# A change to a kernel

A Trainium2 kernel in raw Bass for eight cores. Each change is traced through the code before it is run; then its result is given, and at the end why.

## The inputs

From the reference program:

~~~python
D_MODEL = 2048
BATCH = 1
SEQ = 256
DEPTH = 1
GRID_W = 64
NA_HEADS = 16
NA_HEAD_DIM = 64
NA_WIDTH = NA_HEADS * NA_HEAD_DIM
NA_WIN_R = 8
NA_WIN_C = 16
GLA_HEADS = 4
GLA_DK = D_MODEL // (2 * GLA_HEADS)
GLA_DV = D_MODEL // GLA_HEADS
GLA_K = GLA_HEADS * GLA_DK
GLA_V = GLA_HEADS * GLA_DV
GLA_GATE_RANK = 16
GLA_TAU = 16.0
GLA_CHUNK = 64
PEER_HEADS = 8
PEER_NKEYS = 128
PEER_N = PEER_NKEYS * PEER_NKEYS
PEER_DKEY = 256
PEER_TOPK = 16
PEER_BLOCK = 128
PLE_DIM = 256
LN_EPS = 1e-5
DEEPNORM_ALPHA = (2.0 * DEPTH) ** 0.25
DEEPNORM_BETA = (8.0 * DEPTH) ** -0.25
IN_SPLITS = (NA_WIDTH, NA_WIDTH, NA_WIDTH, GLA_K, GLA_K, GLA_V, GLA_V, GLA_GATE_RANK, GLA_GATE_RANK, D_MODEL, D_MODEL)
IN_WIDTH = sum(IN_SPLITS)
IN_SPLIT_POINTS = tuple(int(c) for c in np.cumsum(IN_SPLITS)[:-1])
kernel_name = 'hybrid_natten_gla_peer_encoder'
_drawn_inputs = setup_inputs
def setup_inputs(seed: int = 0) -> dict:
    key = jax.random.key(seed)
    ks = jax.random.split(key, 25)
    def nrm(k, shape, scale):
        return jax.random.normal(k, shape, jnp.float32) * scale
    L, D = DEPTH, D_MODEL
    return {
        'x': nrm(ks[0], (BATCH, SEQ, D), 1.0),
        'p': nrm(ks[1], (L, BATCH, SEQ, PLE_DIM), 1.0),
        'ln_emb_g': 1.0 + nrm(ks[2], (D,), 0.02),
        'ln_emb_b': nrm(ks[3], (D,), 0.02),
        'w_in': nrm(ks[4], (L, D, IN_WIDTH), D ** -0.5),
        'b_in': nrm(ks[5], (L, IN_WIDTH), 0.01),
        'na_rpb': nrm(ks[6], (L, NA_HEADS, 2 * NA_WIN_R - 1, 2 * NA_WIN_C - 1), 0.1),
        'gla_gk_up_f': nrm(ks[7], (L, GLA_GATE_RANK, GLA_K), GLA_GATE_RANK ** -0.5),
        'gla_gk_bias_f': nrm(ks[8], (L, GLA_K), 0.01),
        'gla_gk_up_b': nrm(ks[9], (L, GLA_GATE_RANK, GLA_K), GLA_GATE_RANK ** -0.5),
        'gla_gk_bias_b': nrm(ks[10], (L, GLA_K), 0.01),
        'gla_norm_g': 1.0 + nrm(ks[11], (L, GLA_DV), 0.02),
        'w_proj_a': nrm(ks[12], (L, NA_WIDTH, D), NA_WIDTH ** -0.5),
        'w_proj_b': nrm(ks[13], (L, GLA_V, D), GLA_V ** -0.5),
        'w_out': nrm(ks[14], (L, D, D), DEEPNORM_BETA * D ** -0.5),
        'ln_a_g': 1.0 + nrm(ks[15], (L, D), 0.02),
        'ln_a_b': nrm(ks[16], (L, D), 0.02),
        'peer_wq': nrm(ks[17], (L, D, PEER_HEADS * PEER_DKEY), D ** -0.5),
        'peer_sub_keys': nrm(ks[18], (L, PEER_HEADS, 2, PEER_NKEYS, PEER_DKEY // 2), (PEER_DKEY // 2) ** -0.5),
        'peer_u': nrm(ks[19], (L, PEER_N, D), D ** -0.5),
        'peer_v': nrm(ks[20], (L, PEER_N, D), DEEPNORM_BETA),
        'w_ple': nrm(ks[21], (L, PLE_DIM, D), DEEPNORM_BETA * PLE_DIM ** -0.5),
        'w_ple_gate': nrm(ks[22], (L, D, D), D ** -0.5),
        'ln_b_g': 1.0 + nrm(ks[23], (L, D), 0.02),
        'ln_b_b': nrm(ks[24], (L, D), 0.02),
    }
def setup_inputs(seed=0):
    import zlib
    import numpy as np
    out = dict(_drawn_inputs(seed))
    spreads = {}
    factors = {'b_in': 2.969,
     'na_rpb': 2.956,
     'gla_gk_bias_f': 8.0,
     'gla_gk_bias_b': 8.0,
     'gla_norm_g': 3.68,
     'ln_b_g': 2.88,
     'ln_b_b': 2.837}
    for name, (base, spread) in spreads.items():
        noise = np.random.default_rng([zlib.crc32(name.encode()), seed]).standard_normal(out[name].shape)
        drawn = base * np.exp(spread * noise) if base else spread * noise
        out[name] = jnp.asarray(drawn.astype(out[name].dtype))
    for name, factor in factors.items():
        out[name] = (out[name] * factor).astype(out[name].dtype)
    return out
~~~

## The kernel

This version passes the check below. Parts that the changes do not touch are left out, as marked.

~~~python
from contextlib import ExitStack
import concourse.bass as bass
from concourse import mybir
CORES = 8
P = 128
D = 2048
T = 256
OWN = T // CORES
KC = D // P
FOLD = P // OWN
FW = D // FOLD
BLOCKS = T // P
# ... lines 13 to 15 left out
GLA_K = GLA_HEADS * DK
KB = GLA_K // P
PEER_HEADS, NKEYS, TOPK = 8, 128, 16
HP = 2 * PEER_HEADS
SLOTS = PEER_HEADS * TOPK * OWN // P
# ... lines 21 to 37 left out
RING = 9
# ... lines 39 to 43 left out
TILES_OF = {"gq": 8, "nq": 8, "gk": 8, "nk": 8, "nv": 8, "gg": KC, "ga": KC, "gb": KC, "gv": KC, "pa": NA_W // P,
# ... lines 45 to 48 left out
def _stream():
    lights = [(m, k) for m in SPREAD for k in range(TILES_OF[m])]
    heavies = [(m, k) for m in HEAVY for k in range(TILES_OF[m])]
    order, done, share = [], 0, 0
# ... lines 53 to 60 left out
STREAM = _stream()
AT = {tile: n for n, tile in enumerate(STREAM)}
DONE = {m: AT[m, n - 1] + 1 for m, n in TILES_OF.items()}
GATHERS = len(STREAM)
ROWS_RING = 6
# ... lines 66 to 71 stand in the diff
SHORT = (["gq_t", "nq_t", "att", "att_t", "h_own", "row_sums"] +
         [f"att_h{n}" for n in range(KC // 4)] +
         ["norm", "na_s0", "na_s1", "na_p0", "na_p1", "o_t", "na_out", "na_out_t", "m_t", "a_sum", "a_var", "h2_t"] +
         [f"rows{n}" for n in range(FOLD)] +
         ["pq_t", "key_scores", "b_sum", "b_var"])
SHORT_AT = {name: n for n, name in enumerate(SHORT)}
FOLDED = ["a_g", "a_b", "b_g", "b_b", "norm", "gg", "ga", "gb", "gv", "q"]
K_IDENT = 0
K_GROUP = K_IDENT + P
K_SAME = K_GROUP + P
K_TOKEN = K_SAME + P
# ... lines 83 to 89 stand in the diff
V_NV = V_NK + KB
V_RANK = V_NV + KB
V_COLS = V_RANK + 1
class Line:
    def __init__(self, eng, sem, nop=False):
        self.eng, self.sem, self.n, self.nop = eng, sem, 0, nop
    def step(self, ins):
        self.n += 1
        ins.then_inc(self.sem, 1)
        self.eng.wait_ge(self.sem, self.n)
        if self.nop:
            self.eng.nop(nofuse=True)
def encoder_layer(nc, x_in, consts, vectors, folded, na_bias, w_in, w_rank, decay_up,
                  w_proj_a, w_proj_b, w_out, p_t, w_ple, peer_wq, keys, w_ple_gate, peer_u, peer_v, out):
    F32, U32, BF16 = mybir.dt.float32, mybir.dt.uint32, mybir.dt.bfloat16
    ALU, ACT, AX = mybir.AluOpType, mybir.ActivationFunctionType, mybir.AxisListType
    with ExitStack() as ctx:
        def sb(name, cols, dt=F32):
            return ctx.enter_context(nc.sbuf_tensor(name, [P, cols], dt))
        def sem(name):
            return ctx.enter_context(nc.semaphore(name))
        ring = sb("weight_ring", RING * TILE)
        const = sb("constants", K_COLS)
# ... lines 113 to 116 left out
        logs = sb("decay_logs", 2 * BLOCKS * GLA_K)
# ... lines 118 to 134 left out
        tmp = sb("folded_tmp", FW)
        cur = sb("folded_sum", FW)
        h2 = sb("h2_own", FW)
        rest = sb("residual2", FW)
        t_a = sb("transposed_a", FW)
        t_b = sb("transposed_b", FW)
# ... lines 141 to 147 stand in the diff
        ln_shift = sb("norm_shift", 1)
        small = sb("small", 32)
# ... lines 150 to 158 stand in the diff
        pair_p = sb("pair_pos", 2 * TOPK, U32)
        ranks = sb("pair_ranks", 4 * TOPK, U32)
        logs_abs = decay[:, 0:2 * BLOCKS * GLA_K]
        att_h = decay[:, 0:KC * P]
        na_v = logs[:, 0:NA_W + FAR_V]
# ... lines 164 to 166 left out
        rows = xn[:, D:2 * D]
# ... lines 168 to 178 left out
        row_of = decay[:, 0:D].bitcast(BF16)
        col_of = logs[:, 0:D].bitcast(BF16)
# ... lines 181 to 190 stand in the diff
        ident = const[:, K_IDENT:K_IDENT + P]
        same = const[:, K_SAME:K_SAME + P]
        group = const[:, K_GROUP:K_GROUP + P]
# ... lines 194 to 200 stand in the diff
            return m.unsqueeze(2).to_broadcast([P, BLOCKS, GLA_HEADS, OWN])
        def near_of(k):
            return logs[:, k * P:(k + 1) * P]
# ... lines 204 to 210 left out
        def folded_table(name, a=0, b=FW):
            n = FOLDED.index(name)
            return 32 * (n % 4), n // 4 * FW + a, n // 4 * FW + b
        def column(at):
            return vec[:, at:at + 1]
        def slot(pos, a=0, b=TILE, p0=0, p1=P):
# ... lines 217 to 223 stand in the diff
            return homes[rows_place(n)][:, a:b]
        def rows_count(n):
            return sum(rows_place(i) == rows_place(n) for i in range(n + 1))
        landed = [sem(f"tile_landed_{n}") for n in range(RING)]
        gathered = [sem(f"rows_gathered_{n}") for n in range(V_RING)]
        x_landed = [sem(f"x_landed_{n}") for n in range(2 * BLOCKS)]
        ident_landed, fold_landed, tables_landed, own_landed, keys_landed = (sem(n) for n in (
            "ident_landed", "folded_landed", "tables_landed", "own_landed", "keys_landed"))
        tile_used, hidden_done, rows_used = sem("tile_used"), sem("hidden_done"), sem("rows_used")
        consts_set = sem("consts_set")
        dve_line, act_line, top_line = sem("dve_line"), sem("act_line"), sem("top_line")
        emb_var, emb_std, emb_shift = sem("emb_var"), sem("emb_std"), sem("emb_shift")
        normed = [sem("normed_0"), sem("normed_1")]
        turned, feat_act, feat_dve = sem("x_turned"), sem("features_act"), sem("features_dve")
        rank_taken, z_min, z_abs = (sem(n) for n in ("rank_taken", "z_min", "z_abs"))
        log_done, logs_ready, decayed = sem("log_done"), sem("logs_ready"), sem("decayed")
        logs_scanned, exponents_ready, decay_taken = sem("logs_scanned"), sem("exponents_ready"), sem("decay_taken")
        same_run_set, near_ready = sem("same_run_set"), sem("near_ready")
        short_done = sem("short_done")
        short_taken = [sem("short_taken_6"), sem("short_taken_7")]
        light_taken = [sem("light_taken_4"), sem("light_taken_5")]
        heavy_act, heavy_dve = sem("all_tokens_taken_act"), sem("all_tokens_taken_dve")
        att_ready, sums_ready, shift_ready = sem("att_ready"), sem("row_sums_ready"), sem("att_shift_ready")
        gg_sig, a_sig, b_sig, rms_done = (sem(n) for n in ("gla_gate_sig", "sig_a_ready", "sig_b_ready", "rms_done"))
        na_max, na_exp, na_probs = sem("na_max"), sem("na_exp"), sem("na_probs")
        gains_done = sem("gains_done")
        merged, ln_square, h2_ready, out_ready = (sem(n) for n in (
            "merged", "ln_square", "h2_ready", "out_ready"))
        ple_sig, rest_ready, gates_shifted, gates_exp = (sem(n) for n in (
            "ple_sig", "residual2_ready", "gates_shifted", "gates_exp"))
        experts_ready, gelu_done, weights_ready = sem("experts_ready"), sem("gelu_done"), sem("expert_weights_ready")
        picks_coded, counted, held_ready, held_turned = (sem(n) for n in (
            "picks_coded", "experts_counted", "experts_held", "held_turned"))
        held_taken, picks_turned, picks_taken, ranked = (sem(n) for n in (
# ... lines 258 to 265 stand in the diff
        def wait_short(eng, name):
            eng.wait_ge(short_done, SHORT_AT[name] + 1)
        def wait_short_taken(eng, name):
            n = SHORT_AT[name]
            eng.wait_ge(short_taken[n % 2], n // 2 + 1)
        def wait_light_taken(eng, m):
            n = LIGHT_AT[m]
            eng.wait_ge(light_taken[n % 2], n // 2 + 1)
# ... lines 274 to 282 left out
        def _(sp):
# ... lines 284 to 292 left out
            for tt in range(BLOCKS):
                for half in range(2):
                    a = tt * D + half * (D // 2)
                    sp.dma_start(xn[:, a:a + D // 2],
                                 x_in[2 * tt + half]).then_inc(x_landed[2 * tt + half], 16)
            sp.dma_start(const[:, 0:K_SAME], consts[:, 0:K_SAME]).then_inc(ident_landed, 16)
            sp.dma_start(vec[:], vectors).then_inc(ident_landed, 16)
            for r in range(4):
                sp.dma_start(fold[32 * r:32 * r + FOLD, :], folded[r]).then_inc(fold_landed, 16)
            for pos, (m, k) in enumerate(STREAM):
                if (m, k) == ("up", 0):
                    sp.dma_start(const[:, K_SAME:K_COLS], consts[:, K_SAME:K_COLS]).then_inc(tables_landed, 16)
                if pos >= RING:
                    sp.wait_ge(tile_used, pos - RING + 1)
                dst, src = source(m, k)
                sp.dma_start(dst, src).then_inc(landed[pos % RING], 16)
            sp.wait_ge(out_ready, 1)
            sp.dma_start(out, tmp[:]).then_inc(out_stored, 16)
            sp.wait_ge(out_stored, 16)
        @block.gpsimd
        def _(pool):
            pool.wait_ge(tile_used, AT["gk", 0])
# ... lines 315 to 321 left out
                pool.tensor_copy(near_of(k).rearrange("p (r c) -> p r c", c=OWN), h[:, :, 0:OWN]).then_inc(near_ready, 1)
                pool.tensor_copy(far_of(k).rearrange("p (r c) -> p r c", c=NEAR_COLS - OWN), h[:, :, OWN:NEAR_COLS]).then_inc(near_ready, 1)
# ... lines 324 to 360 stand in the diff
                return pe.matmul(dst, lhs, rhs, start=start, stop=stop, skip_group_check=True)
            def spread(dst, name, a=0, b=FW, stop=True):
                p, a, b = folded_table(name, a, b)
                return mm(dst, group[p:p + FOLD, :], fold[p:p + FOLD, a:b], True, stop)
            def arrive(pos):
                pe.wait_ge(landed[pos % RING], 16 * (pos // RING + 1))
# ... lines 367 to 378 left out
            def low_rank():
# ... lines 380 to 385 left out
                ins.then_inc(tile_used, 1)
            def expand(d):
# ... lines 388 to 397 left out
                ins.then_inc(tile_used, 1)
            def own_columns(c):
                return lambda k: h_t[:, k * T:k * T + OWN]
            def blocks_of(t):
                return lambda c: lambda k: t[:, k % 4 * P + k // 4 * OWN:k % 4 * P + (k // 4 + 1) * OWN]
# ... lines 403 to 559 left out
                wait_short_taken(pe, "na_out")
                turn("na_out_t", nq, 2)
            def final_gains():
# ... lines 563 to 569 stand in the diff
                return t[:, a + n * P:a + (n + 1) * P]
            def count_experts():
                pe.wait_ge(picks_coded, 1)
                for t in range(OWN):
# ... lines 574 to 579 stand in the diff
                    for t in range(4):
                        ins = mm(bank(1 + n % 3, t * P, (t + 1) * P), by_token(row_of, 4 * n + t), ident_b, True, True)
                    ins.then_inc(picks_turned, 1)
            def rank_experts():
                pe.wait_ge(held_ready, 1)
                mm(bank(0, P, 2 * P), held, ident_b, True, True).then_inc(held_turned, 1)
                pe.wait_ge(held_taken, 1)
                mm(bank(0, 2 * P, 3 * P), held_t, above, True, False)
                mm(bank(0, 2 * P, 3 * P), above, total, False, True).then_inc(ranked, 1)
            def look_up():
                pe.wait_ge(ranks_split, 1)
                pe.wait_ge(picks_taken, OWN // 4)
                for n in range(OWN // 4):
                    if n >= 3:
                        pe.wait_ge(lookup_taken, n - 2)
                    for t in range(4):
                        dst = bank(1 + n % 3, t * P, (t + 1) * P)
# ... lines 597 to 615 stand in the diff
            def norm_sums(x, m, n):
                wait_light_taken(pe, m)
# ... lines 618 to 620 left out
            def repeat_rows(c):
# ... lines 622 to 624 left out
                mm(bank(short_bank(name)), same[r, :], h2[r, :], True, True).then_inc(short_done, 1)
            def key_scores():
                wait_short_taken(pe, "pq_t")
# ... lines 628 to 648 left out
            after = {n: [] for n in range(len(STREAM))}
            first = AT["up", 1] + 6
            after[first + 2 * KB].append(gq_turned)
            after[first + 2 * KB + 1].append(nq_turned)
            first = AT["gk", 7] + 8
# ... lines 654 to 660 left out
            first = AT["nk", 7] + 3
# ... lines 662 to 664 left out
            first = AT["nv", 7] + 2
            after[first + 2].append(na_values)
            after[first + 3].append(na_out_turned)
            after[first + 4].append(final_gains)
            for c in range(FOLD):
# ... lines 670 to 680 stand in the diff
                         "pa": (lambda c: lambda k: y_t[:, k * OWN:(k + 1) * OWN], None),
                         "pb": (blocks_of(t_a), None), "wo": (blocks_of(t_b), None),
                         "wq": (blocks_of(t_a), None), "pg": (blocks_of(t_a), None),
                         "ple": (lambda c: lambda k: p_own[:, k * OWN:(k + 1) * OWN], None)}
            for pos, (m, k) in enumerate(STREAM):
# ... lines 686 to 709 left out
                elif m in HEAVY:
                    heavy(m, k)
                else:
                    lhs, table = weight_of[m]
                    light(m, k, lhs, table)
# ... lines 715 to 728 stand in the diff
        def _(act):
            line = Line(act, act_line)
            def taken(name, ins):
                ins.then_inc(short_taken[SHORT_AT[name] % 2], 1)
            def copy_short(name, dst, a=0, b=FW):
# ... lines 734 to 751 left out
            act.wait_ge(tile_used, AT["rank", 0] + 1)
# ... lines 753 to 756 left out
            half = BLOCKS * GLA_K
            for d in range(2):
                act.wait_ge(z_min, d + 1)
                act.activation(logs_abs[:, d * half:(d + 1) * half], ps[:, 0:half], ACT.Abs).then_inc(z_abs, 1)
# ... lines 761 to 768 left out
            def take_light(m, dst, func, scale=1.0, width=FW):
                act.wait_ge(tile_used, DONE[m])
# ... lines 771 to 788 left out
            def take_heavy(m, at, dst, step, tokens):
                act.wait_ge(tile_used, DONE[m])
# ... lines 791 to 796 left out
            take_light("gg", tmp[:], ACT.Sigmoid).then_inc(gg_sig, 1)
# ... lines 798 to 813 left out
            act.wait_ge(tile_used, DONE["gv"])
# ... lines 815 to 817 left out
            act.wait_ge(tile_used, DONE["nv"])
            act.activation(na_v[:, 0:FW], bank(0), ACT.Copy).then_inc(heavy_act, 1)
            copy_short("m_t", t_b[:])
            def norm_spread(x):
                name = f"{x}_var"
                wait_short_taken(act, f"{x}_sum")
                act.activation(tmp[:], cur[:], ACT.Square, bias=small[:, 1:2], accum_out=small[:, 2:3]).then_inc(ln_square, 1)
# ... lines 825 to 830 stand in the diff
                copy_short(f"rows{c}", rows[:, c * FW:(c + 1) * FW])
            act.wait_ge(h2_ready, 1)
            light_out("wq", take_light("wq", tmp[:], ACT.Copy))
            copy_short("pq_t", t_b[:])
            copy_short("key_scores", scores)
            act.wait_ge(gates_shifted, 1)
            act.activation(gate[:], gate[:], ACT.Exp).then_inc(gates_exp, 1)
            for n in range(OWN // 4):
                act.wait_ge(picks_turned, n + 1)
                act.activation(row_t[:, n * FW:(n + 1) * FW], bank(1 + n % 3), ACT.Copy).then_inc(picks_taken, 1)
# ... lines 841 to 853 stand in the diff
        def _(dve):
            line = Line(dve, dve_line)
# ... lines 856 to 864 left out
            for tt in range(BLOCKS):
# ... lines 866 to 874 left out
                if tt == 0:
                    dve.wait_ge(emb_var, 1)
                    dve.scalar_tensor_tensor(out=ln_shift[:], in0=ln_mv[:, 0:1], scalar=-1.0, in1=ln_sd[:, 1:2],
                                             op0=ALU.mult, op1=ALU.mult).then_inc(emb_shift, 1)
                else:
                    dve.wait_ge(emb_var, 2)
                    v = xn[:, tt * D:(tt + 1) * D]
                    dve.tensor_scalar(v, v, ln_mv[:, 2 * tt:2 * tt + 1], ln_sd[:, 2 * tt + 1:2 * tt + 2],
                                      ALU.subtract, ALU.mult).then_inc(normed[1], 1)
# ... lines 884 to 890 left out
            half = BLOCKS * GLA_K
            for d in range(2):
                dve.wait_ge(tile_used, AT["up", d] + 1)
                dve.tensor_scalar(logs[:, d * half:(d + 1) * half], ps[:, 0:half], 0.0, None, ALU.min).then_inc(z_min, 1)
            dve.wait_ge(z_min, 2)
            for d in range(2):
                dve.wait_ge(log_done, d + 1)
                v = logs[:, d * half:(d + 1) * half]
                dve.tensor_tensor(v, v, logs_abs[:, d * half:(d + 1) * half], ALU.subtract).then_inc(logs_ready, 1)
            dve.wait_ge(same_run_set, 1)
            for d in range(2):
                dve.wait_ge(logs_ready, d + 1)
                v = logs[:, d * half:(d + 1) * half]
                dve.tensor_tensor_scan(v, k_t[:], v, 0.0, ALU.mult, ALU.add).then_inc(logs_scanned, 1)
# ... lines 905 to 1052 left out
            wait_short_taken(dve, "key_scores")
# ... lines 1054 to 1085 left out
            dve.scalar_tensor_tensor(out=experts[:], in0=row_col[:, 0:2 * TOPK], scalar=float(NKEYS),
                                     in1=row_col[:, 2 * TOPK:4 * TOPK], op0=ALU.mult, op1=ALU.add).then_inc(experts_ready, 1)
# ... lines 1088 to 1092 left out
            def spread_by(x, n):
                return x.unsqueeze(2).to_broadcast([P, OWN, n])
            def along(x, n):
                return x.unsqueeze(1).to_broadcast([P, OWN, n])
            def by_token(t, n):
                return t.rearrange("p (t n) -> p t n", n=n)
            def code_picks():
# ... lines 1100 to 1118 stand in the diff
                dve.tensor_copy(rank_hi, rank_u[:, 2 * P:3 * P]).then_inc(ranks_split, 1)
            def take_ranks(n):
                dve.wait_ge(looked_up, n + 1)
                if n >= 4:
                    dve.wait_ge(lookup_taken, n - 3)
                for t in range(4):
                    at = 4 * n + t
                    ins = dve.scalar_tensor_tensor(out=looked[:, at % 16 * P:(at % 16 + 1) * P], in0=bank(1 + n % 3, t * P, (t + 1) * P), scalar=1.0,
# ... lines 1127 to 1164 stand in the diff
                wait_light_taken(dve, "pg")
                dve.wait_ge(tile_used, DONE["ple"])
                line.step(dve.tensor_tensor(rest[:], sig_a[:], bank(LIGHT_BANK["ple"]), ALU.mult))
# ... lines 1168 to 1197 stand in the diff
            layer_norm("b", 2, 2, 3, tmp, out_ready)
def _own_tokens(core):
    import numpy as np
    first = core * OWN
    down = first % GRID_W >= GRID_W // 2
    order = (first + OWN - 1 - np.arange(T) if down else first + np.arange(T)) % T
# ... lines 1204 to 1208 left out
def _constants(core):
    import numpy as np
    own, order, _, down = _own_tokens(core)
# ... lines 1212 to 1214 left out
    c[:, K_SAME:K_SAME + P] = p % OWN == q % OWN
    c[:, K_GROUP:K_GROUP + P] = p % 32 == q // OWN
# ... lines 1217 to 1222 stand in the diff
        seen.reshape(2, BLOCKS, P, OWN).transpose(2, 0, 1, 3).reshape(P, -1))
    return c
def _shared(a):
# ... lines 1226 to 1234 left out
    tiles = []
    for m, at in IN_COLS.items():
        rows = D // TILES_OF[m] // P
# ... lines 1238 to 1244 left out
def _of_core(a, core):
    import numpy as np
    own, order, near, down = _own_tokens(core)
# ... lines 1248 to 1294 left out
~~~

## The check

Each version is built for the chip and then run in the instruction-level simulator with its race detector on. The run must end, and the outputs must be finite and agree with the reference within bounds. A version can fail by a data race, a semaphore race, a deadlock, NaN or inf, wrong values, a read of memory that it has not written, or a refusal by the build. The simulator fills memory that was never written with NaN and refuses most reads of bytes that still belong to an earlier tile.

## Change 1, to the kernel above

~~~diff
--- before.py
+++ after.py
@@ -66,6 +66,15 @@
 TURN = 9
 U_RING = 2 + ROWS_RING
 V_RING = U_RING + (RING - ROWS_RING) + 2
+SHARED = 4
+ALL_TILES = SLOTS + SHARED
+def _rows_order(first, every):
+    order = list(range(SLOTS))
+    for k in range(SHARED):
+        order.insert(first + every * k, SLOTS + k)
+    return order
+U_ROWS = _rows_order(14, 3)
+V_ROWS = _rows_order(20, 2)
 LIGHT = SPREAD + LATE + ("y",)
 LIGHT_AT = {m: n for n, m in enumerate(LIGHT)}
 LIGHT_BANK = {m: 4 + n % 2 for n, m in enumerate(LIGHT)}
@@ -83,7 +92,8 @@
 K_MASK = K_TOKEN + OWN
 K_IOTA = K_MASK + 2 * BLOCKS * OWN
 K_PART = K_IOTA + P
-K_COLS = K_PART + 1
+K_TURN = K_PART + 1
+K_COLS = K_TURN + P
 V_GAIN, V_SHIFT = 0, KC
 V_GK = 2 * KC
 V_NK = V_GK + KB
@@ -141,7 +151,7 @@
         p_own = sb("p_t_own", PLE // P * OWN)
         ones = sb("ones", P)
         eps = sb("eps", 1)
-        w_sel = sb("expert_weight_sel", SLOTS * OWN)
+        w_sel = sb("expert_weight_sel", ALL_TILES * OWN)
         ln_st = sb("norm_stats", BLOCKS * 4 * 6)
         ln_mv = sb("norm_mean_var", 2 * BLOCKS)
         ln_sd = sb("norm_std", 2 * BLOCKS)
@@ -150,9 +160,10 @@
         hidden = sb("hidden", 3 * SLOTS)
         gate = sb("expert_gate", SLOTS)
         experts = sb("expert_index", SLOTS, U32)
-        experts_v = sb("expert_index_once", SLOTS, U32)
-        pick = sb("picks_by_token", 8 * OWN)
+        experts_once = sb("expert_index_once", ALL_TILES, U32)
+        pick = sb("picks_by_token", 10 * OWN)
         pick_u = sb("pick_ranks", 3 * OWN, U32)
+        rank_f = sb("rank_values", P)
         rank_u = sb("expert_ranks", 3 * P, U32)
         small_b = sb("rank_tables", 7 * P, BF16)
         top_i = sb("top_index", 4 * TOPK, U32)
@@ -181,10 +192,11 @@
         row_t = k_t[:, 0:D].bitcast(BF16)
         place_of = decay[:, 0:OWN * P]
         tile_of = logs[:, D:2 * D]
-        tile_w = logs[:, 0:OWN * SLOTS]
+        shared_t = logs[:, 0:D]
         looked = h_t[:, 0:OWN // 2 * P]
         held, held_t, total, above, ident_b, rank_hi, rank_lo = (small_b[:, n * P:(n + 1) * P] for n in range(7))
-        row_p, col_p, id_p, rank_p, tile_p, line_p, w_p, spare_p = (pick[:, n * OWN:(n + 1) * OWN] for n in range(8))
+        row_p, col_p, id_p, rank_p, tile_p, line_p, gate_p, code_p = (pick[:, n * OWN:(n + 1) * OWN] for n in range(8))
+        once_p = pick[:, 8 * OWN:10 * OWN]
         ps = ctx.enter_context(nc.psum_tensor("psum", [P, 8 * FW], F32))
         def bank(n, a=0, b=FW, p0=0, p1=P):
             return ps[p0:p1, n * FW + a:n * FW + b]
@@ -194,7 +206,8 @@
         token = const[:, K_TOKEN:K_TOKEN + OWN]
         iota = const[:, K_IOTA:K_IOTA + TOPK]
         iota_all = const[:, K_IOTA:K_IOTA + P]
-        iota_tile = const[:, K_IOTA:K_IOTA + SLOTS]
+        iota_tile = const[:, K_IOTA:K_IOTA + SHARED]
+        turn_groups = const[:, K_TURN:K_TURN + P]
         def mask(d):
             a = K_MASK + d * BLOCKS * OWN
             m = const[:, a:a + BLOCKS * OWN].rearrange("p (j i) -> p j i", j=BLOCKS)
@@ -217,7 +230,7 @@
             s = pos % RING * TILE
             return ring[p0:p1, s + a:s + b]
         def rows_place(n):
-            return n % U_RING if n < SLOTS else (U_RING + n - SLOTS) % V_RING
+            return n % U_RING if n < ALL_TILES else (U_RING + n - ALL_TILES) % V_RING
         def rows_slot(n, a=0, b=TILE):
             homes = ([xn[:, 0:D], h_t[:, D:2 * D]] + [slot(GATHERS + i) for i in range(ROWS_RING)] +
                      [slot(GATHERS + i) for i in range(ROWS_RING, RING)] + [k_t[:, 0:D], h_t[:, 0:D]])
@@ -258,8 +271,13 @@
             "held_taken", "picks_turned", "picks_taken", "experts_ranked"))
         ranks_split, looked_up, lookup_taken, placed = (sem(n) for n in (
             "ranks_split", "ranks_looked_up", "lookup_taken", "picks_placed"))
-        listed, once_ready, weights_placed, weights_moved = (sem(n) for n in (
-            "experts_listed", "experts_once_ready", "weights_placed", "weights_moved"))
+        listed, once_ready, rows_coded, once_coded = (sem(n) for n in (
+            "experts_listed", "experts_once_ready", "pick_rows_coded", "once_coded"))
+        once_turned, shared_ready, shared_turned, shared_taken = (sem(n) for n in (
+            "once_turned", "shared_list_ready", "shared_turned", "shared_taken"))
+        shared_scored, shared_summed, shared_hidden, shared_gelu = (sem(n) for n in (
+            "shared_scored", "shared_summed", "shared_hidden", "shared_gelu"))
+        shared_weights = sem("shared_weights_ready")
         out_stored = sem("out_stored")
         def short_bank(name):
             return 6 + SHORT_AT[name] % 2
@@ -324,37 +342,44 @@
             wait_short(pool, f"att_h{KC // 4 - 1}")
             pool.dma_start(key_t, keys).then_inc(keys_landed, 16)
             pool.wait_ge(experts_ready, 1)
-            for n in range(2 * SLOTS):
-                g = n % SLOTS
-                if n < SLOTS:
-                    if n == 1:
-                        pool.wait_ge(picks_coded, 1)
-                    elif 2 <= n < U_RING:
-                        pool.wait_ge(tile_used, GATHERS + n - 2 - RING + 1)
-                    elif n >= U_RING:
-                        pool.wait_ge(hidden_done, n - U_RING + 1)
-                    pool.indirect_dma_start(
-                        out=rows_slot(n), out_offset=None, in_=peer_u,
-                        in_offset=bass.IndirectOffsetOnAxis(ap=experts[:, g:g + 1], axis=0),
-                    ).then_inc(gathered[rows_place(n)], 16)
-                    continue
-                if g == 0:
+            def index_of(r):
+                return experts[:, 0:1] if r == 0 else experts_once[:, r:r + 1]
+            def wait_u_done(n):
+                r = U_ROWS[n]
+                if r < SLOTS:
+                    pool.wait_ge(hidden_done, r + 1)
+                else:
+                    pool.wait_ge(shared_turned, 4 * (r - SLOTS + 1))
+            for n, r in enumerate(U_ROWS):
+                if n == 1:
                     pool.wait_ge(once_ready, 1)
-                if g < RING - ROWS_RING:
-                    pool.wait_ge(tile_used, GATHERS + ROWS_RING + g - RING + 1)
-                elif g == RING - ROWS_RING:
-                    pool.wait_ge(looked_up, OWN // 4)
-                elif g == RING - ROWS_RING + 1:
-                    pool.wait_ge(lookup_taken, OWN // 4)
-                elif g < V_RING:
-                    pool.wait_ge(hidden_done, SLOTS - V_RING + g + 1)
-                else:
-                    pool.wait_ge(rows_used, g - V_RING + 1)
+                if r == SLOTS:
+                    pool.wait_ge(shared_ready, 1)
+                if 2 <= n < U_RING:
+                    pool.wait_ge(tile_used, GATHERS + n - 2 - RING + 1)
+                elif n >= U_RING:
+                    wait_u_done(n - U_RING)
                 pool.indirect_dma_start(
-                    out=rows_slot(n), out_offset=None, in_=peer_v,
-                    in_offset=bass.IndirectOffsetOnAxis(ap=experts_v[:, g:g + 1], axis=0),
+                    out=rows_slot(n), out_offset=None, in_=peer_u,
+                    in_offset=bass.IndirectOffsetOnAxis(ap=index_of(r), axis=0),
                     bounds_check=NKEYS * NKEYS - 1, oob_is_err=False,
                 ).then_inc(gathered[rows_place(n)], 16)
+            for m, r in enumerate(V_ROWS):
+                if m < RING - ROWS_RING:
+                    pool.wait_ge(tile_used, GATHERS + ROWS_RING + m - RING + 1)
+                elif m == RING - ROWS_RING:
+                    pool.wait_ge(looked_up, OWN // 4)
+                elif m == RING - ROWS_RING + 1:
+                    pool.wait_ge(lookup_taken, OWN // 4)
+                elif m < V_RING:
+                    wait_u_done(max(n for n in range(ALL_TILES) if rows_place(n) == rows_place(ALL_TILES + m)))
+                else:
+                    pool.wait_ge(rows_used, m - V_RING + 1)
+                pool.indirect_dma_start(
+                    out=rows_slot(ALL_TILES + m), out_offset=None, in_=peer_v,
+                    in_offset=bass.IndirectOffsetOnAxis(ap=index_of(r), axis=0),
+                    bounds_check=NKEYS * NKEYS - 1, oob_is_err=False,
+                ).then_inc(gathered[rows_place(ALL_TILES + m)], 16)
         @block.tensor
         def _(pe):
             def mm(dst, lhs, rhs, start, stop):
@@ -563,7 +588,7 @@
                 spread(bank(0), "a_g")
                 spread(bank(1), "a_b").then_inc(gains_done, 1)
             def last_gains():
-                pe.wait_ge(lookup_taken, OWN // 4)
+                pe.wait_ge(shared_taken, 4 * SHARED)
                 spread(bank(2), "b_g")
                 spread(bank(3), "b_b").then_inc(gains_done, 1)
             def by_token(t, n, a=0):
@@ -574,6 +599,7 @@
                     ins = mm(bank(0, 0, P), by_token(row_of, t), by_token(col_of, t), t == 0, t == OWN - 1)
                 ins.then_inc(counted, 1)
             def turn_picks():
+                pe.wait_ge(rows_coded, 1)
                 for n in range(OWN // 4):
                     if n >= 3:
                         pe.wait_ge(picks_taken, n - 2)
@@ -597,19 +623,49 @@
                         mm(dst, by_token(row_t, 4 * n + t), rank_hi, True, False)
                         ins = mm(dst, by_token(row_t, 4 * n + t), rank_lo, False, True)
                     ins.then_inc(looked_up, 1)
-            def list_experts():
+            def turn_once():
+                pe.wait_ge(once_coded, 1)
+                mm(bank(0, 3 * P, 3 * P + 2 * OWN), turn_groups, once_p, True, True).then_inc(once_turned, 1)
+            def list_shared():
                 pe.wait_ge(placed, 1)
+                w = 3 * SHARED
                 for t in range(OWN):
-                    ins = mm(bank(0, 3 * P, 3 * P + 2 * SLOTS), by_token(place_of, t),
-                             tile_of[:, t * 2 * SLOTS:(t + 1) * 2 * SLOTS], t == 0, t == OWN - 1)
+                    ins = mm(bank(0, t * w, (t + 1) * w), by_token(place_of, t), tile_of[:, t * w:(t + 1) * w], True, True)
                 ins.then_inc(listed, 1)
-            def place_weights():
-                pe.wait_ge(weights_placed, 1)
-                for t in range(OWN):
-                    ins = mm(bank(0, t * SLOTS, (t + 1) * SLOTS), by_token(place_of, t),
-                             tile_w[:, t * SLOTS:(t + 1) * SLOTS], True, True)
-                    if t % 16 == 15:
-                        ins.then_inc(weights_moved, 1)
+            def turn_shared(j):
+                k, q = j // 4, j % 4
+                n = U_ROWS.index(SLOTS + k)
+                if q == 0:
+                    pe.wait_ge(gathered[rows_place(n)], 16 * rows_count(n))
+                if j >= 3:
+                    pe.wait_ge(shared_taken, j - 2)
+                for c in range(FOLD):
+                    ins = pe.transpose(bank(1 + j % 3, c * P, (c + 1) * P), rows_slot(n, (4 * q + c) * P, (4 * q + c + 1) * P),
+                                       ident)
+                ins.then_inc(shared_turned, 1)
+            def score_shared(j):
+                k, q = j // 4, j % 4
+                pe.wait_ge(shared_taken, j + 1)
+                for c in range(FOLD):
+                    a = (j % 4 * FOLD + c) * P
+                    ins = mm(bank(4, k * P, (k + 1) * P, OWN * c, OWN * (c + 1)), blocks_of(t_a)(c)(4 * q + c),
+                             shared_t[:, a:a + P], q == 0, q == 3)
+                ins.then_inc(shared_scored, 1)
+            def sum_shared(k):
+                pe.wait_ge(shared_summed, k + 1)
+                mm(bank(0, 3 * P + k * OWN, 3 * P + (k + 1) * OWN), tmp[:, k * P:(k + 1) * P], token, True,
+                   True).then_inc(shared_hidden, 1)
+            def hidden_of_shared():
+                wait_light_taken(pe, "pg")
+                pe.wait_ge(lookup_taken, OWN // 4)
+                for j in range(4 * SHARED + 2):
+                    if j < 4 * SHARED:
+                        turn_shared(j)
+                    if j >= 2:
+                        score_shared(j - 2)
+                    if j >= 6 and (j - 2) % 4 == 1:
+                        sum_shared((j - 2) // 4 - 1)
+                sum_shared(SHARED - 1)
             def add_groups(name, col):
                 short_free(pe, name)
                 mm(bank(short_bank(name), 0, 1), same, small[:, col:col + 1], True, True).then_inc(short_done, 1)
@@ -670,11 +726,11 @@
                 after[AT["wq", 2 + 2 * c]].append(lambda c=c: repeat_rows(c))
             after[AT["pg", 0]].append(pq_turned)
             after[AT["pg", 1]].append(key_scores)
-            after[AT["pg", 12]].append(count_experts)
-            after[AT["pg", 13]].append(turn_picks)
-            after[AT["pg", 14]].append(rank_experts)
-            after[AT["pg", 15]].append(look_up)
-            after[AT["ple", 1]] += [last_gains, list_experts]
+            after[AT["pg", 10]].append(turn_picks)
+            after[AT["pg", 11]] += [count_experts, rank_experts]
+            after[AT["pg", 12]].append(look_up)
+            after[AT["pg", 13]].append(turn_once)
+            after[AT["ple", 1]] += [list_shared, hidden_of_shared, last_gains]
             weight_of = {"gq": (own_columns, ("q", 0, 256)), "nq": (own_columns, ("q", 256, 512)),
                          "gg": (own_columns, ("gg",)), "ga": (own_columns, ("ga",)), "gb": (own_columns, ("gb",)),
                          "gv": (lambda c: lambda k: att_h[:, k * P + c * OWN:k * P + (c + 1) * OWN], ("gv",)),
@@ -715,14 +771,14 @@
                 for short in after[pos]:
                     short()
             wait_light_taken(pe, LIGHT[LIGHT_AT["y"] - 2])
-            place_weights()
-            pe.wait_ge(weights_ready, 2)
-            for g in range(SLOTS):
-                n = SLOTS + g
+            pe.wait_ge(weights_ready, 1)
+            pe.wait_ge(shared_weights, 1)
+            for m, r in enumerate(V_ROWS):
+                n = ALL_TILES + m
                 pe.wait_ge(gathered[rows_place(n)], 16 * rows_count(n))
                 for c in range(FOLD):
-                    ins = mm(bank(LIGHT_BANK["y"], 0, FW, OWN * c, OWN * (c + 1)), w_sel[:, g * OWN:(g + 1) * OWN],
-                             rows_slot(n, c * FW, (c + 1) * FW), g == 0, g == SLOTS - 1)
+                    ins = mm(bank(LIGHT_BANK["y"], 0, FW, OWN * c, OWN * (c + 1)), w_sel[:, r * OWN:(r + 1) * OWN],
+                             rows_slot(n, c * FW, (c + 1) * FW), m == 0, m == ALL_TILES - 1)
                 ins.then_inc(rows_used, 1)
             norm_sums("b", "y", 2)
         @block.scalar
@@ -825,6 +881,9 @@
                 wait_short(act, name)
                 ins = act.activation(small[:, 3:4], bank(short_bank(name), 0, 1), ACT.Sqrt, bias=eps[:], scale=1.0 / D)
                 taken(name, ins)
+            def sum_of_shared(k):
+                act.wait_ge(shared_scored, 4 * (k + 1))
+                act.activation(tmp[:, k * P:(k + 1) * P], bank(4, k * P, (k + 1) * P), ACT.Copy).then_inc(shared_summed, 1)
             norm_spread("a")
             copy_short("h2_t", t_a[:])
             for c in range(FOLD):
@@ -841,13 +900,19 @@
             act.wait_ge(held_turned, 1)
             act.activation(held_t, bank(0, P, 2 * P), ACT.Copy).then_inc(held_taken, 1)
             light_out("pg", take_light("pg", sig_a[:], ACT.Sigmoid))
-            for half in range(2):
-                a, b = half * SLOTS // 2, (half + 1) * SLOTS // 2
-                act.wait_ge(hidden_done, b)
-                act.activation(hidden[:, SLOTS + a:SLOTS + b], hidden[:, a:b], ACT.Gelu).then_inc(gelu_done, 1)
-            by_tile = w_sel[:].rearrange("p (g t) -> p t g", t=OWN)
-            act.wait_ge(weights_moved, 1)
-            act.activation(by_tile[:, 0:16], bank(0).rearrange("p (t g) -> p t g", g=SLOTS), ACT.Copy).then_inc(weights_ready, 1)
+            act.wait_ge(lookup_taken, OWN // 4)
+            for j in range(4 * SHARED):
+                act.wait_ge(shared_turned, j + 1)
+                if j >= 4:
+                    act.wait_ge(shared_scored, j - 3)
+                act.activation(shared_t[:, j % 4 * FW:(j % 4 + 1) * FW], bank(1 + j % 3), ACT.Copy).then_inc(shared_taken, 1)
+                if j >= 6 and j % 4 == 2:
+                    sum_of_shared(j // 4 - 1)
+            sum_of_shared(SHARED - 1)
+            act.wait_ge(shared_hidden, SHARED)
+            act.activation(cur[:, 0:SHARED * OWN], bank(0, 3 * P, 3 * P + SHARED * OWN), ACT.Gelu).then_inc(shared_gelu, 1)
+            act.wait_ge(hidden_done, SLOTS)
+            act.activation(hidden[:, SLOTS:2 * SLOTS], hidden[:, 0:SLOTS], ACT.Gelu).then_inc(gelu_done, 1)
             act.activation(small[:, 24:25], eps[:], ACT.Sqrt)
             norm_spread("b")
         @block.vector
@@ -1100,19 +1165,26 @@
                 dve.tensor_copy(ident_b, ident)
                 dve.tensor_scalar(above, iota_all, const[:, K_PART:K_PART + 1], None, ALU.is_gt)
                 dve.transpose(row_p, row_col[:, 0:2 * TOPK])
+                dve.transpose(gate_p, gate[:])
                 line.step(dve.transpose(col_p, row_col[:, 2 * TOPK:4 * TOPK]))
+                line.step(dve.scalar_tensor_tensor(out=code_p, in0=token[:, 0:1].to_broadcast([P, OWN]), scalar=-4.0 * NKEYS,
+                                                   in1=row_p, op0=ALU.mult, op1=ALU.add))
                 dve.scalar_tensor_tensor(out=id_p, in0=row_p, scalar=float(NKEYS), in1=col_p, op0=ALU.mult, op1=ALU.add)
-                dve.tensor_tensor(by_token(row_of, P), along(iota_all, P), spread_by(row_p, P), ALU.is_equal)
+                dve.tensor_tensor(by_token(row_of, P), along(iota_all, P), spread_by(code_p, P),
+                                  ALU.is_equal).then_inc(rows_coded, 1)
                 dve.tensor_tensor(by_token(col_of, P), along(iota_all, P), spread_by(col_p, P),
                                   ALU.is_equal).then_inc(picks_coded, 1)
             def hold_experts():
                 dve.wait_ge(counted, 1)
-                line.step(dve.tensor_scalar(held, bank(0, 0, P), 1.0, None, ALU.min))
+                line.step(dve.tensor_scalar(held, bank(0, 0, P), 1.5, None, ALU.is_ge))
                 line.step(dve.tensor_reduce(small[:, 26:27], held, AX.X, ALU.add))
                 dve.tensor_scalar(total, ones[:], small[:, 26:27], None, ALU.mult).then_inc(held_ready, 1)
             def split_ranks():
                 dve.wait_ge(ranked, 1)
-                line.step(dve.tensor_copy(rank_u[:, 0:P], bank(0, 2 * P, 3 * P)))
+                line.step(dve.scalar_tensor_tensor(out=rank_f[:], in0=bank(0, 2 * P, 3 * P), scalar=1.0, in1=held, op0=ALU.add,
+                                                   op1=ALU.mult))
+                line.step(dve.scalar_tensor_tensor(out=rank_u[:, 0:P], in0=rank_f[:], scalar=SHARED * P + 0.5, in1=rank_f[:],
+                                                   op0=ALU.is_lt, op1=ALU.mult))
                 dve.tensor_scalar(rank_u[:, P:2 * P], rank_u[:, 0:P], SLOTS - 1, None, ALU.bitwise_and)
                 line.step(dve.tensor_scalar(rank_u[:, 2 * P:3 * P], rank_u[:, 0:P], (P - 1) * SLOTS, None, ALU.bitwise_and))
                 dve.tensor_copy(rank_lo, rank_u[:, P:2 * P])
@@ -1127,38 +1199,60 @@
                                                    in1=col_of[:, at * P:(at + 1) * P], op0=ALU.mult, op1=ALU.mult,
                                                    accum_out=rank_p[:, at:at + 1])
                 ins.then_inc(lookup_taken, 1)
+            def list_once():
+                dve.wait_ge(lookup_taken, OWN // 4)
+                line.step(dve.tensor_scalar(code_p, rank_p, 0.5, 4.0 * NKEYS * NKEYS, ALU.is_gt, ALU.mult))
+                dve.tensor_tensor(once_p[:, 0:OWN], code_p, id_p, ALU.add)
+                dve.scalar_tensor_tensor(out=once_p[:, OWN:2 * OWN], in0=rank_p, scalar=0.5, in1=gate_p, op0=ALU.is_lt,
+                                         op1=ALU.mult).then_inc(once_coded, 1)
+                dve.wait_ge(once_turned, 1)
+                line.step(dve.transpose(row_p, bank(0, 3 * P, 3 * P + OWN)))
+                dve.tensor_copy(experts_once[:, 0:SLOTS], row_p).then_inc(once_ready, 1)
+                dve.transpose(gate[:], bank(0, 3 * P + OWN, 3 * P + 2 * OWN))
             def split_places():
-                dve.wait_ge(lookup_taken, OWN // 4)
-                line.step(dve.tensor_copy(pick_u[:, 0:OWN], rank_p))
-                dve.tensor_scalar(pick_u[:, OWN:2 * OWN], pick_u[:, 0:OWN], SLOTS - 1, None, ALU.bitwise_and)
-                line.step(dve.tensor_scalar(pick_u[:, 2 * OWN:3 * OWN], pick_u[:, 0:OWN], 5, None, ALU.logical_shift_right))
+                line.step(dve.tensor_scalar(pick_u[:, 0:OWN], rank_p, SHARED - 1.0, None, ALU.add))
+                dve.tensor_scalar(pick_u[:, OWN:2 * OWN], pick_u[:, 0:OWN], SHARED - 1, None, ALU.bitwise_and)
+                line.step(dve.tensor_scalar(pick_u[:, 2 * OWN:3 * OWN], pick_u[:, 0:OWN], 2, None, ALU.logical_shift_right))
                 dve.tensor_copy(tile_p, pick_u[:, OWN:2 * OWN])
                 line.step(dve.tensor_copy(line_p, pick_u[:, 2 * OWN:3 * OWN]))
                 line.step(dve.scalar_tensor_tensor(out=pick_u[:, 2 * OWN:3 * OWN], in0=line_p, scalar=float(TURN), in1=tile_p,
                                                    op0=ALU.mult, op1=ALU.add))
                 line.step(dve.tensor_scalar(pick_u[:, 0:OWN], pick_u[:, 2 * OWN:3 * OWN], P - 1, None, ALU.bitwise_and))
-                line.step(dve.tensor_copy(line_p, pick_u[:, 0:OWN]))
-            tiles = by_token(tile_of, 2 * SLOTS)
+                dve.tensor_copy(line_p, pick_u[:, 0:OWN])
+                line.step(dve.tensor_scalar(code_p, rank_p, 0.5, 4.0 * SHARED, ALU.is_lt, ALU.mult))
+                line.step(dve.tensor_tensor(tile_p, tile_p, code_p, ALU.subtract))
+            tiles = tile_of[:, 0:OWN * 3 * SHARED].rearrange("p (t n) -> p t n", n=3 * SHARED)
             def code_tiles():
-                line.step(dve.tensor_tensor(tiles[:, :, SLOTS:2 * SLOTS], along(iota_tile, SLOTS), spread_by(tile_p, SLOTS),
+                line.step(dve.tensor_tensor(tiles[:, :, SHARED:2 * SHARED], along(iota_tile, SHARED), spread_by(tile_p, SHARED),
                                             ALU.is_equal))
-                dve.tensor_tensor(tiles[:, :, 0:SLOTS], tiles[:, :, SLOTS:2 * SLOTS], spread_by(id_p, SLOTS), ALU.mult)
+                dve.tensor_tensor(tiles[:, :, 0:SHARED], tiles[:, :, SHARED:2 * SHARED], spread_by(id_p, SHARED), ALU.mult)
+                dve.tensor_tensor(tiles[:, :, 2 * SHARED:3 * SHARED], tiles[:, :, SHARED:2 * SHARED], spread_by(gate_p, SHARED),
+                                  ALU.mult)
             def code_places(n):
                 t = slice(n * OWN // 2, (n + 1) * OWN // 2)
                 ins = dve.tensor_tensor(by_token(place_of, P)[:, t], along(iota_all, P)[:, t], spread_by(line_p, P)[:, t],
                                         ALU.is_equal)
                 if n == 1:
                     ins.then_inc(placed, 1)
+            by_tile = bank(0, 0, OWN * 3 * SHARED).rearrange("p (t n) -> p n t", n=3 * SHARED)
             def take_list():
                 dve.wait_ge(listed, 1)
-                ids, times = bank(0, 3 * P, 3 * P + SLOTS), bank(0, 3 * P + SLOTS, 3 * P + 2 * SLOTS)
-                line.step(dve.tensor_scalar(spare_p, times, 1.0, None, ALU.max))
-                line.step(dve.reciprocal(spare_p, spare_p))
-                line.step(dve.tensor_tensor(spare_p, spare_p, ids, ALU.mult))
-                line.step(dve.tensor_scalar(rank_p, times, 0.5, 4.0 * NKEYS * NKEYS, ALU.is_lt, ALU.mult))
-                dve.scalar_tensor_tensor(out=experts_v[:], in0=spare_p, scalar=0.25, in1=rank_p, op0=ALU.add,
-                                         op1=ALU.add).then_inc(once_ready, 1)
+                sums = pick[:, 0:2 * SHARED]
+                line.step(dve.tensor_reduce(sums, by_tile[:, 0:2 * SHARED], AX.X, ALU.add))
+                ids, times = sums[:, 0:SHARED], sums[:, SHARED:2 * SHARED]
+                spare, left = code_p[:, 0:SHARED], code_p[:, SHARED:2 * SHARED]
+                line.step(dve.tensor_scalar(spare, times, 1.0, None, ALU.max))
+                line.step(dve.reciprocal(spare, spare))
+                line.step(dve.tensor_tensor(spare, spare, ids, ALU.mult))
+                line.step(dve.tensor_scalar(left, times, 0.5, 4.0 * NKEYS * NKEYS, ALU.is_lt, ALU.mult))
+                dve.scalar_tensor_tensor(out=experts_once[:, SLOTS:ALL_TILES], in0=spare, scalar=0.25, in1=left, op0=ALU.add,
+                                         op1=ALU.add).then_inc(shared_ready, 1)
             code_picks()
+            hold_experts()
+            split_ranks()
+            for n in range(OWN // 4):
+                take_ranks(n)
+            list_once()
             wait_short_taken(dve, f"rows{FOLD - 2}")
             wait_short_taken(dve, f"rows{FOLD - 1}")
             def residual():
@@ -1168,30 +1262,28 @@
                 line.step(dve.scalar_tensor_tensor(out=rest[:], in0=h2[:], scalar=ALPHA, in1=rest[:], op0=ALU.mult,
                                                    op1=ALU.add))
             def expert_weights():
-                dve.wait_ge(gelu_done, 2)
+                dve.wait_ge(shared_gelu, 1)
+                dve.tensor_tensor(w_sel[:, SLOTS * OWN:].rearrange("p (n t) -> p n t", t=OWN),
+                                  cur[:, 0:SHARED * OWN].rearrange("p (n t) -> p n t", t=OWN),
+                                  by_tile[:, 2 * SHARED:3 * SHARED], ALU.mult).then_inc(shared_weights, 1)
+                dve.wait_ge(gelu_done, 1)
                 w = hidden[:, 2 * SLOTS:3 * SLOTS]
                 line.step(dve.tensor_tensor(w, hidden[:, SLOTS:2 * SLOTS], gate[:], ALU.mult))
-                line.step(dve.transpose(w_p, w))
-                dve.tensor_tensor(by_token(tile_w, SLOTS), tiles[:, :, SLOTS:2 * SLOTS], spread_by(w_p, SLOTS),
-                                  ALU.mult).then_inc(weights_placed, 1)
-                dve.wait_ge(weights_moved, 2)
-                dve.tensor_copy(w_sel[:].rearrange("p (g t) -> p t g", t=OWN)[:, 16:32],
-                                bank(1).rearrange("p (t g) -> p t g", g=SLOTS)).then_inc(weights_ready, 1)
+                dve.tensor_tensor(w_sel[:, 0:SLOTS * OWN].rearrange("p (g t) -> p g t", t=OWN), spread_by(w, OWN),
+                                  along(token, OWN), ALU.mult).then_inc(weights_ready, 1)
             def hidden_of(g):
-                dve.wait_ge(gathered[rows_place(g)], 16 * rows_count(g))
-                dve.scalar_tensor_tensor(out=rows_slot(g), in0=rows_slot(g), scalar=1.0, in1=rows, op0=ALU.mult, op1=ALU.mult,
+                n = U_ROWS.index(g)
+                dve.wait_ge(gathered[rows_place(n)], 16 * rows_count(n))
+                dve.scalar_tensor_tensor(out=rows_slot(n), in0=rows_slot(n), scalar=1.0, in1=rows, op0=ALU.mult, op1=ALU.mult,
                                          accum_out=hidden[:, g:g + 1]).then_inc(hidden_done, 1)
-            beside = {0: [hold_experts], 1: [split_ranks], 2: [lambda: take_ranks(0), lambda: take_ranks(1)],
-                      3: [lambda: take_ranks(2), lambda: take_ranks(3), lambda: take_ranks(4)],
-                      4: [lambda: take_ranks(5), lambda: take_ranks(6)], 5: [lambda: take_ranks(7), split_places],
-                      6: [code_tiles], 8: [lambda: code_places(0)], 10: [lambda: code_places(1)],
-                      16: [take_list], 18: [residual]}
+            beside = {0: [split_places, code_tiles], 1: [lambda: code_places(0)], 2: [lambda: code_places(1)],
+                      8: [take_list], 18: [residual]}
             for g in range(SLOTS):
                 hidden_of(g)
                 for work in beside.get(g, []):
                     work()
             expert_weights()
-            dve.wait_ge(rows_used, SLOTS)
+            dve.wait_ge(rows_used, ALL_TILES)
             ins = dve.scalar_tensor_tensor(out=cur[:], in0=rest[:], scalar=1.0, in1=bank(LIGHT_BANK["y"]),
                                            op0=ALU.mult, op1=ALU.add, accum_out=small[:, 0:1])
             light_out("y", ins)
@@ -1217,6 +1309,7 @@
     c[:, K_TOKEN:K_TOKEN + OWN] = p % OWN == np.arange(OWN)[None]
     c[:, K_IOTA:K_IOTA + P] = q
     c[:, K_PART] = np.arange(P)
+    c[:, K_TURN:K_TURN + P] = (p % 32 == q % 32) & (q // 32 == (p // 32 + p % 32) % FOLD)
     seen = np.stack([order[:, None] <= own[None], order[:, None] > own[None]])
     seen = seen[::-1] if down else seen
     c[:, K_MASK:K_MASK + 2 * BLOCKS * OWN] = (
~~~

### Trace

1. The hunks in order.
   - Constants: `SHARED = 4`, `ALL_TILES = 36`, `U_ROWS`, `V_ROWS`; `K_TURN` adds 128 constant columns.
   - Buffers: `w_sel` grows to 36*32 columns, `experts_once` replaces `experts_v`, `pick` becomes 10*OWN wide, `rank_f` is new, and `shared_t = logs[:, 0:D]` is new.
   - Semaphores: the weights-placed pair goes; `rows_coded`, `once_coded`, `once_turned` and the `shared_*` group arrive.
   - Pool: the gather loop is rewritten as two and every gather is bounds-checked.
   - PE: `turn_once`, `list_shared`, `turn_shared`, `score_shared`, `sum_shared` (banks 0, 1-3, 4); the call positions move; the final loop runs over 36 tiles.
   - ACT: `sum_of_shared`, the copies into `shared_t`, two Gelus.
   - DVE: `code_picks`, `hold_experts`, `split_ranks`, `list_once`, `split_places`, `code_tiles`, `take_list`, `expert_weights`, `hidden_of`, `beside`.
   - Host: the `K_TURN` table.

2. Gather order. `U_ROWS` holds 32, 33, 34, 35 at n = 14, 17, 20, 23. U places are n % 8; V places are (8+m) % 13. For n = 8 the wait is `hidden_done` 1. For n = 22 (place 6, last held by n = 14) it is `shared_turned` 4, and for n = 31 it is 16. For V, m = 5 takes place 0, whose last U user is n = 32 with r = 28, so `hidden_done` 29. m = 12 takes place 7, last user n = 31, r = 27. m = 13 waits `rows_used` 1. Each place has its reader finished before it is refilled, so each `gathered` semaphore has one DMA in flight.

3. Do the pool waits form a cycle? `if r == SLOTS: pool.wait_ge(shared_ready, 1)` sits at n = 14. `take_list` runs after `hidden_of(8)`, which needs gather n = 8 and `hidden_done` 1 only. `listed` needs `placed`, given after g = 2. PE reaches `list_shared` after the last stream tile without needing the pool. At PE j = 12 gather n = 23 is needed, behind n = 22, which needs `shared_turned` 4, given at j = 3. No cycle appears.

4. PE/ACT pipeline. PE j = 0, 1 turn. At j = 2 it turns 2 and scores 0 (`shared_taken` 1); at j = 3 turn 3 needs `shared_taken` 1 and score 1 needs `shared_taken` 2. ACT j = 4 needs `shared_scored` 1, given at PE j = 2. ACT j = 6 copies, then `sum_of_shared(0)` needs `shared_scored` 4, given at PE j = 5. PE j = 7 calls `sum_shared(0)`; j = 11 and 15 follow with 1 and 2, and the last call comes after the loop. This progresses to the end.

5. Which rows does r = 0 use? `code_p` subtracts 512 on partitions with p % 32 == 0, which after the block transpose are slot 0 of each group. Their one-hot row is zero, so their rank is 0 and their gate is kept. `K_TURN` moves slot g of group q to group (q+g) % 4; for g = 0 nothing moves, so `experts[:, 0:1]` matches. The token stays p % 32, which agrees with `rows` and `token`.

6. Shared ranks. Held means count >= 2, ranks run from 1, and ranks above 512 become 0. Rank 1 gives (1+3)&3 = 0 and line 1; rank 512 gives 515&3 = 3 and line 128. Line*9+tile mod 128 is one-to-one within each tile. Rank 0 has 16 subtracted from its tile, so nothing matches. `tiles` uses 32*12 = 384 columns, and so does bank 0. High rank parts stay multiples of 32 up to 512, exact in bf16.

7. Arithmetic of the shared scores. `blocks_of(t_a)(c)(4q+c)` is `t_a[:, c*P + q*OWN ...]`, feature chunk 4q+c. `shared_t` at (q*4+c)*P holds the same chunk. Four c parts fall in four quadrants, and `token` sums them. Each quadrant has one group open at a time, started at q = 0. `cur` times `by_tile[:, 8:12]` has order (k, t), as `w_sel` needs.

8. Skipped rows leave old bytes in their slot. Their gate, in `gate` or for the shared tiles in `by_tile[:, 8:12]`, is zero, so finite old bytes vanish. For place 1 the earlier contents of `h_t[:, D:2*D]` come from left-out lines and cannot be settled.

9. Does `dve.transpose(gate_p, gate[:])` read a finished gate? The lines around the last gate write (1088 to 1092) are left out. The Trainium skill's page on VectorE says that the DRAIN after every DVE op does not make a same-engine read-after-write safe, so a wait or an explicit drain is needed. Its presence is not visible, so this stays open.

10. Bank 0. `turn_once` writes 3P to 3P+64; DVE reads both halves before the later `placed` increment, and `list_shared` waits for that. `take_list` reads before `shared_ready`, and no shared gather, hence no `sum_shared`, can precede it. ACT reads the hidden columns after `shared_hidden` 4, and DVE reads the gates after `shared_gelu`. Bank 0 is ordered throughout.

11. Banks 1 to 3. `turn_shared(j)` refills the bank of j-3 after `shared_taken` j-2, and ACT copies after `shared_turned` j+1. `last_gains` waits for `shared_taken` 16. These are ordered.

12. Bank 4 is written by PE for k = 0..3 at columns k*P, and ACT reads it in `sum_of_shared`. Is the k = 0 read ordered against the k = 1 writes? ACT at j = 6 issues copy 6 (`shared_turned` 7), then waits `shared_scored` 4 and reads `bank(4, 0, P)` on all partitions. PE at j = 6 issues turn 6, then `score_shared(4)`, whose only wait is `pe.wait_ge(shared_taken, j + 1)` with value 5. ACT copy 4 gives that, two copies before the read. At j = 7 PE issues turn 7 (`shared_taken` 5) and `score_shared(5)` (`shared_taken` 6, given by copy 5). Only afterwards does `sum_shared(0)` wait `shared_summed` 1.

13. Does anything else order them? The read waits for scores 0 to 3 and for turn 6, all earlier than score 4. Score 4 waits for nothing later than copy 4, and score 5 for nothing later than copy 5. Both are therefore unordered with the read of bank 4. The columns differ (0:128 against 128:256), but the bank and all four quadrants are the same. The Trainium skill's PSUM page says that a TensorE write and a ScalarE read in one bank and quadrant collide even at disjoint columns, and asks for a guard by bank. Score 4 also carries `start` true, which clears the bank's written bits while the read may run. The same holds for k = 1 (scores 8, 9) and k = 2 (scores 12, 13). The last read, k = 3, is ordered, since no score follows.

14. Is the overlap likely in time? Copy 6 waits for the end of turn 6, and score 4 stands behind turn 6 on PE and waits for copy 4. ACT's read starts right after copy 6, a 512-column copy, while PE works through score 4, turn 7 and score 5. The windows lie together.

15. Remaining places. `tmp` is rewritten by `norm_spread("b")` only after ACT waited `shared_hidden` 4. `shared_t` replaces `col_of` only after `lookup_taken` 8, and `place_of` replaces `row_of` after the same count. Bank 4 for `y` is entered after `shared_weights`, past ACT's last read.

16. Values, gather slots and waits close. Bank 4 does not: ACT's copy of one shared tile's scores and PE's first two scores of the next are unordered in one bank. The open gate read of step 9 would also be a race. The forecast is a data race of the PSUM bank kind; the remaining chance is that disjoint columns are not flagged.

Verdict before the run: it fails with a data race (chance of passing: 30 in 100).

### Result

The version failed with a data race.

~~~text
PsumBankConflict: PSUM bank conflict (core 0): Activation READ(psum) and the earlier PE WRITE(psum) both use PSUM bank 4, partitions 0-31, and nothing orders them: the earlier instruction is PE instruction #1520 and engine Activation is only synchronized with PE instructions through #1511.
Prior Instruction I-2570 :  PE Matmult wait:S[shared_taken]>=6 out=[dt.float32@psum_set+2176:[[4096, 32], [1, 128]]] in=[dt.float32@decay_logs_set+512:[[4096, 128], [1, 128]], dt.float32@transposed_a_set+32:[[512, 128], [1, 32]]] start_tensor_calc=False stop_tensor_calc=False tile_size=(128, 32) tile_position=(0, 0) 
Current Instruction I-3032 : ACT Activation wait:S[shared_scored]>=4 out=[dt.float32@folded_tmp_set:[[512, 128], [1, 128]]] in=[dt.float32@psum_set+2048:[[4096, 128], [1, 128]], 0, 1, 0] func=ActivationFunctionType.Copy  update:S[shared_summed]++1
~~~

## Trying a fix

Steps 12 and 13 found this. PE instruction #1520, waiting on shared_taken>=6, is score 5 into bank 4 from psum column 2176; Activation's copy, waiting on shared_scored>=4, reads from 2048 and knows PE only through #1511. A repair must hold each next tile's first score until shared_summed counts the previous copy.

~~~diff
--- before.py
+++ after.py
@@ -647,4 +647,6 @@
                 k, q = j // 4, j % 4
                 pe.wait_ge(shared_taken, j + 1)
+                if k and q == 0:
+                    pe.wait_ge(shared_summed, k)
                 for c in range(FOLD):
                     a = (j % 4 * FOLD + c) * P
~~~

Scores 4, 8 and 12 now follow ACT's reads 0, 1 and 2, and later scores follow in queue order. A new wait could deadlock, but ACT needs only turns 6, 10 and 14 and scores 3, 7 and 11, all issued earlier by PE. The read for k = 3 has no later score. Left-out contents of skipped slots and a second hidden race remain the risk; the bank order itself closes. Chance of passing: 84 in 100.

The patched version passed the check.

The run confirms that the added wait clears the bank 4 race without a deadlock; the patched version was not run on a chip. It cures the fault and keeps the change, giving up the overlap of scores 4, 5, 8, 9, 12 and 13 with the preceding copy out of bank 4. The sentence "A repair must hold" above is too strong: giving neighbouring tiles different banks, with each bank's reuse ordered, would also do.

## Why change 1 failed

The rule that decides is in the message (same bank, nothing orders them) and in the Trainium skill's PSUM page: a TensorE write and a ScalarE read in one bank and quadrant collide even at disjoint columns, with error 1004 and mostly wrong reads. Before the change no shared scores existed, and `wait_light_taken(pe, LIGHT[LIGHT_AT["y"] - 2])` held PE until the earlier light result was taken. On a chip the fault would do harm whenever the two overlap.

The trace in hindsight. The forecast was right. Steps 12 and 13 decided it.

Step 3 is false in "needs gather n = 8 and `hidden_done` 1 only". The pool reaches n = 8 after `once_ready` at n = 1 and `tile_used` waits for n = 2 to 7 as well. Its "without needing the pool" holds only for the gathers from n = 3 on: the pool also loads the keys for the key scores, and the `placed` count that `list_shared` waits for needs gathers 0 to 2. Its finding of no cycle stands.

Step 14's timing is a guess, and step 15's bank 4 for `y` rests on the left-out contents of the `LIGHT` lists.

The result settles step 16's doubt, since disjoint columns were flagged. The doubts of steps 8 and 9 stand on lines that the patched version keeps, so they do not fail this check; the chip stays open.

To carry over. When a software pipeline lets PE start the next group before another engine has copied out the last one, check that PE's wait covers that copy's increment or a later one that is ordered after it, and compare PSUM banks and quadrants, not columns.
